# A change to a kernel

A Trainium2 kernel in Tile for eight cores. Each change is traced through the code before it is run; then its result is given, and at the end why.

## The inputs

From the reference program:

~~~python
D_MODEL = 1024
BATCH = 1
SEQ = 1024
DEPTH = 1
CHUNK = 64
N_MEM = 256
EPS = 1e-6
ROPE_THETA = 10000.0
NEG = -1e30
A_HEADS = 4
A_DK = 64
A_DV = 2 * A_DK
A_QK_W = A_HEADS * 2 * A_DK
A_WIDTH = A_HEADS * A_DV
Q_BLOCK = 128
B_HEADS = 8
B_DH = 64
B_WIDTH = B_HEADS * B_DH
B_LEFT_CHUNKS = 8
B_MAX_REL = 256
X_HEADS = 4
X_DH = D_MODEL // X_HEADS
D_FF = -(-(8 * D_MODEL) // (3 * 256)) * 256
OFF_QA = 0
OFF_KA = OFF_QA + A_QK_W
OFF_VA = OFF_KA + A_QK_W
OFF_QB = OFF_VA + A_WIDTH
OFF_KB = OFF_QB + B_WIDTH
OFF_VB = OFF_KB + B_WIDTH
OFF_GA = OFF_VB + B_WIDTH
OFF_GB = OFF_GA + D_MODEL
IN_COLS = OFF_GB + D_MODEL
kernel_name = "hybrid_diffattn_chunkband_memxattn_swiglu"
_drawn_inputs = setup_float32
def setup_float32(seed: int = 0) -> dict:
    key = jax.random.key(0)
    ks = jax.random.split(key, 24)
    nrm = lambda k, shape, sc: jax.random.normal(k, shape, jnp.float32) * sc
    gain = lambda k, shape: 1.0 + 0.05 * jax.random.normal(k, shape, jnp.float32)
    L = DEPTH
    return {
        "x": nrm(ks[0], (BATCH, SEQ, D_MODEL), 1.0),
        "mem": nrm(ks[1], (BATCH, N_MEM, D_MODEL), 1.0),
        "norm_mix_g": gain(ks[2], (L, D_MODEL)),
        "w_in": nrm(ks[3], (L, D_MODEL, IN_COLS), D_MODEL ** -0.5),
        "lam_q1": nrm(ks[4], (L, A_DK), 0.1),
        "lam_k1": nrm(ks[5], (L, A_DK), 0.1),
        "lam_q2": nrm(ks[6], (L, A_DK), 0.1),
        "lam_k2": nrm(ks[7], (L, A_DK), 0.1),
        "subln_g": gain(ks[8], (L, A_DV)),
        "rel_bias": nrm(ks[9], (L, B_HEADS, 2 * B_MAX_REL + 1), 0.1),
        "w_up_a": nrm(ks[10], (L, A_WIDTH, D_MODEL), A_WIDTH ** -0.5),
        "w_up_b": nrm(ks[11], (L, B_WIDTH, D_MODEL), B_WIDTH ** -0.5),
        "w_out": nrm(ks[12], (L, D_MODEL, D_MODEL), D_MODEL ** -0.5),
        "norm_cross_g": gain(ks[13], (L, D_MODEL)),
        "norm_mem_g": gain(ks[14], (L, D_MODEL)),
        "w_cq": nrm(ks[15], (L, D_MODEL, D_MODEL), D_MODEL ** -0.5),
        "w_ckv": nrm(ks[16], (L, D_MODEL, 2 * D_MODEL), D_MODEL ** -0.5),
        "w_co": nrm(ks[17], (L, D_MODEL, D_MODEL), D_MODEL ** -0.5),
        "norm_ffn_g": gain(ks[18], (L, D_MODEL)),
        "w_gate_up": nrm(ks[19], (L, D_MODEL, 2 * D_FF), D_MODEL ** -0.5),
        "w_down": nrm(ks[20], (L, D_FF, D_MODEL), D_FF ** -0.5),
        "norm_final_g": gain(ks[21], (D_MODEL,)),
    }
def setup_float32(seed=0):
    import zlib
    import numpy as np
    out = dict(_drawn_inputs(seed))
    spreads = {}
    factors = {'lam_k1': 4.019,
     'lam_q2': 4.261,
     'rel_bias': 8.0,
     'norm_cross_g': 8.0,
     'norm_mem_g': 7.287,
     'norm_ffn_g': 8.0}
    for name, (base, spread) in spreads.items():
        noise = np.random.default_rng([zlib.crc32(name.encode()), seed]).standard_normal(out[name].shape)
        drawn = base * np.exp(spread * noise) if base else spread * noise
        out[name] = __import__('jax').numpy.asarray(drawn.astype(out[name].dtype))
    for name, factor in factors.items():
        out[name] = (out[name] * factor).astype(out[name].dtype)
    return out
def setup_inputs():
    return {k: jnp.asarray(v).astype(jnp.bfloat16) for k, v in setup_float32(0).items()}
~~~

## The kernel

This version passes the check below. Parts that the changes do not touch are left out, as marked.

~~~python
import numpy as np
import ml_dtypes
from concourse import mybir, bass
I32 = mybir.dt.int32
BF = mybir.dt.bfloat16
H = mybir.dt.float16
FR = mybir.dt.float32r
F32 = mybir.dt.float32
ACTF = mybir.ActivationFunctionType
ALU = mybir.AluOpType
AX = mybir.AxisListType
NEG = -1e30
EPS = 1e-6
LAM_INIT = 0.8 - 0.6
def input_shard_spec():
    return {"rel_bias": (None, ("core_a", "core_b", "hbm"), None)}
def _consts():
    eye = np.eye(128, dtype=np.float32)
    anti = eye[::-1].copy()
    mask = np.zeros((128, 128), np.float32)
    mask[:64, 64:] = NEG
    cm = np.concatenate([eye, anti, mask], axis=1).astype(ml_dtypes.bfloat16)
    inv = 1.0 / (10000.0 ** (np.arange(0, 64, 2, dtype=np.float32) / 64))
    ang = np.arange(1024, dtype=np.float32)[None, :] * inv[:, None]
    c, s = np.cos(ang), np.sin(ang)
    tab = np.stack([np.concatenate([c, c], 0), np.concatenate([s, -s], 0)], axis=1)
    return cm, np.ascontiguousarray(tab).astype(np.float16)
def kernel(tc, ins, outs):
    nc = tc.nc
    G8 = [list(range(8))]
    out = outs[0]
    x, mem, w_in = ins["x"], ins["mem"], ins["w_in"]
    cm_np, tab_np = _consts()
    cm_d = nc.inline_tensor(cm_np, name="cm_const")
    tab_d = nc.inline_tensor(tab_np, name="tab_const")
    def kp(w, n0=None, n1=None):
        a = w[0].rearrange("(k p) n -> p k n", p=128)
        return a if n0 is None else a[:, :, n0:n1]
    P = tc.tile_pool(name="P", bufs=1)
    pp = P.__enter__()
    PS = tc.tile_pool(name="PS", bufs=1, space=bass.MemoryType.PSUM)
    ps = PS.__enter__()
    def big():
        return ps.tile([128, 1024], F32, tag="big", bufs=2, name="big")
    def sm():
        return ps.tile([128, 512], F32, tag="sm", bufs=4, name="sm")
    def pst(dt):
        return ps.tile([128, 1024], dt, tag="sm", bufs=4, name="pst")
    def wtile(name, dt=BF):
        return pp.tile([128, 8, 1024], dt, tag="W", bufs=8, name=name)
    xall = wtile("xall")
    Win = wtile("Win")
    hT = wtile("hT")
    WinB, WinH = Win[:], Win[:].bitcast(H)
    W_qk, W_vv, W_kv = WinH[:, :, 0:256], WinH[:, :, 256:448], WinH[:, :, 704:960]
    W_ups, W_out, W_cq, W_co = (wtile(n) for n in ("W_ups", "W_out", "W_cq", "W_co"))
    CH = [(i * 512, min(512, 2816 - i * 512)) for i in range(6)]
    W_gu = {}
    Gr = pp.tile([128, 8, 256], H, name="Gr")
    yAr = pp.tile([128, 8, 128], H, name="yAr")
    yBr = pp.tile([128, 8, 64], H, name="yBr")
    KVr = pp.tile([128, 8, 512], H, name="KVr")
    rs_all = pp.tile([128, 8, 1], F32, name="rs_all")
    cm = pp.tile([128, 384], BF, name="cm")
    ident, anti, maskA = cm[:, 0:128], cm[:, 128:256], cm[:, 256:384]
    id16 = pp.tile([128, 128], H, name="id16")
    id2 = pp.tile([128, 128], BF, name="id2")
    idr = pp.tile([128, 128], FR, name="idr")
    id2r = pp.tile([128, 128], FR, name="id2r")
    ones = pp.tile([128, 128], H, name="ones")
    onec = pp.tile([128, 1], BF, name="onec")
    grow = pp.tile([32, 128], BF, name="grow")
    gf = pp.tile([128, 4, 8], F32, name="gf")
    gh = pp.tile([128, 8], F32, name="gh")
    xoT = pp.tile([128, 8, 128], BF, name="xoT")
    x1T = pp.tile([128, 8, 128], FR, name="x1T")
    subg = pp.tile([128, 1], BF, name="subg")
    subf = pp.tile([128, 1], F32, name="subf")
# ... lines 79 to 84 stand in the diff
    ep = EP.__enter__()
    tab = ep.tile([64, 2, 1024], H, name="tab")
    rb = ep.tile([128, 1024], H, name="rb")
    x_own = ep.tile([128, 1024], BF, tag="xo", name="x_own")
    rs_own = ep.tile([128, 1], F32, name="rs_own")
    e1 = ep.tile([1, 768], BF, name="e1")
    TB = ep.tile([128, 640], BF, name="TB")
    QA = ep.tile([128, 1024], H, name="QA")
    KA = ep.tile([128, 1024], H, name="KA")
    QB = ep.tile([128, 1024], H, name="QB")
    KB = ep.tile([128, 1024], H, name="KB")
    NMA = ep.tile([128, 8, 65], H, name="NMA")
    NMB = ep.tile([128, 8], H, name="NMB")
    VV = ep.tile([128, 8, 194], H, name="VV")
    yB_s = ep.tile([128, 8, 64], H, name="yB_s")
    mT = ep.tile([128, 8, 256], BF, tag="mg", name="mT")
    mraw = ep.tile([128, 2, 1024], BF, tag="mr", name="mraw")
    rbm = ep.tile([128, 256], H, name="rbm")
    DR = tc.tile_pool(name="DR", bufs=1, space=bass.MemoryType.DRAM)
# ... lines 104 to 158 stand in the diff
        w = pool["s"].tile([128, 3, n], F32, tag="nw", bufs=3, name="nw")
        wi_ = w[:].bitcast(I32)
        nc.vector.tensor_scalar(w[:, 0], m, 256.0 * eps, None, ALU.add)
        nc.vector.tensor_scalar(wi_[:, 1], wi_[:, 0], 1, None, ALU.logical_shift_right)
        nc.vector.tensor_scalar(wi_[:, 1], wi_[:, 1], -1.0, float(0x5F3759DF), ALU.mult, ALU.add)
        for c in (3.0, 12.0):
            dst = w[:, 1] if c == 3.0 else y
            if n == 1:
                nc.vector.scalar_tensor_tensor(w[:, 2], w[:, 1], w[:, 0], w[:, 1], ALU.mult, ALU.mult)
            else:
                nc.vector.tensor_tensor(w[:, 2], w[:, 1], w[:, 1], ALU.mult)
                nc.vector.tensor_tensor(w[:, 2], w[:, 2], w[:, 0], ALU.mult)
            nc.vector.scalar_tensor_tensor(dst, w[:, 2], c, w[:, 1], ALU.subtract, ALU.mult)
    def transp(src, dst, ev):
        p = pst(BF)
        for k in range(8):
# ... lines 175 to 250 stand in the diff
        while c < hi:
            n = min(hi, (c // step + 1) * step)
            yield c, n
            c = n
    def max_A(t):
        w = (t + 1) * 128
        p = big()
        for a, b in pieces(0, w):
            nc.tensor.matmul(p[:, a:b], QA[:, t * 128:(t + 1) * 128], KA[:, a:b], start=True, stop=(b != w))
        nc.tensor.matmul(p[:, w - 128:w], ident, maskA, start=False, stop=True)
        nc.vector.tensor_reduce(NMA[:, t, 64:65], p[:, 0:w], AX.X, ALU.max, negate=True)
    def max_B(t):
        k0 = max(0, t - 4)
        w = (t + 1 - k0) * 128
        p = big()
        for a, b in pieces(0, w):
            nc.tensor.matmul(p[:, a:b], QB[:, t * 128:(t + 1) * 128], KB[:, k0 * 128 + a:k0 * 128 + b], start=True, stop=False)
        for kt in range(k0, t + 1):
            d = t - kt
            o = (kt - k0) * 128
            nc.tensor.matmul(p[:, o:o + 128], TB[:, d * 128:(d + 1) * 128], anti, start=False, stop=(o + 128 == w or (o + 128) % 512 == 0))
        nc.vector.tensor_reduce(NMB[:, t:t + 1], p[:, 0:w], AX.X, ALU.max, negate=True)
    def v_proj(t):
        p = sm()
# ... lines 275 to 304 stand in the diff
        nc.vector.tensor_tensor(KV_s[:, 0:256], p[:, 0:256], rbm[:], ALU.mult)
        p = sm()
        for t in range(2):
            for k in range(8):
                nc.tensor.matmul(p[:, t * 128:(t + 1) * 128], mT[:, k, t * 128:(t + 1) * 128], W_kv[:, k, 128:256], start=(k == 0), stop=(k == 7))
# ... lines 310 to 331 stand in the diff
        for a, b in pieces(0, w):
            nc.tensor.matmul(p[:, a:b], KA[:, kt * 128:(kt + 1) * 128], QA[:, kt * 128 + a:kt * 128 + b], start=True, stop=(a != 0))
        nc.tensor.matmul(p[:, 0:128], maskA, ident, start=False, stop=True)
        nc.scalar.activation(PTA[kt][:, :], p[:, 0:w], ACTF.Exp, scale=0.125)
    def st_B(kt):
        w = 128 * (min(kt + 4, 7) - kt + 1)
        p = big()
        for a, b in pieces(0, w):
            nc.tensor.matmul(p[:, a:b], KB[:, kt * 128:(kt + 1) * 128], QB[:, kt * 128 + a:kt * 128 + b], start=True, stop=False)
            nc.tensor.matmul(p[:, a:b], anti, TB[:, a:b], start=False, stop=True)
        nc.scalar.activation(PTB[kt][:, :], p[:, 0:w], ACTF.Exp, scale=0.125)
    def g_proj(ab, hh):
        hs = slice(hh * 512, hh * 512 + 512)
        p = sm()
        for k in range(8):
# ... lines 347 to 353 stand in the diff
            o = (t - kt) * 128
            nc.tensor.matmul(p[:, 0:129], PTA[kt][:, o:o + 128], VV[:, kt, 0:129], start=(kt == 0), stop=(kt == t))
        rs = ep.tile([128, 1], F32, tag="rs", bufs=4, name="rs")
        nc.vector.reciprocal(rs[:], p[:, 0:1])
        nc.vector.tensor_scalar(yA_s[:, t, :], p[:, 1:129], rs[:], None, ALU.mult)
    def pv_B(t):
        p = sm()
        k0 = max(0, t - 4)
        for kt in range(k0, t + 1):
            o = (t - kt) * 128
            nc.tensor.matmul(p[:, 0:65], PTB[kt][:, o:o + 128], VV[:, kt, 129:194], start=(kt == k0), stop=(kt == t))
        rs = ep.tile([128, 1], F32, tag="rs", bufs=4, name="rs")
        nc.vector.reciprocal(rs[:], p[:, 64:65])
# ... lines 367 to 391 stand in the diff
    load_gu(3)
    DR.__exit__(None, None, None)
    EP.__exit__(None, None, None)
    col.__exit__(None, None, None)
    LP = tc.tile_pool(name="L", bufs=1, reuse_waits="tile")
    lp = LP.__enter__()
    pool["s"] = lp
    every = lp.tile([128, 8, 1024], BF, name="every")
    rs_ev = lp.tile([128, 8, 1], F32, name="rs_ev")
    W_dn = []
    wd = ins["w_down"][0].rearrange("(k p) n -> p k n", p=128)
    def load_dn():
        a = len(W_dn)
        b = min(a + 8, 22)
        w = wtile("W_dn")
        m = (a + b) // 2
        for c, d in ((a, m), (m, b)):
            nc.sync.dma_start(out=w[:, c - a:d - a, :], in_=wd[:, c:d, :])
        W_dn.extend(w[:, i, :] for i in range(b - a))
    l2 = lp.tile([128, 2, 64], F32, name="l2")
    nc.vector.tensor_tensor(l2[:, 0], lamt[:, 0], lamt[:, 1], ALU.mult)
    nc.vector.tensor_tensor(l2[:, 1], lamt[:, 2], lamt[:, 3], ALU.mult)
    nc.vector.tensor_reduce(lam[:, 0:2], l2[:], AX.X, ALU.add)
    nc.scalar.activation(lam[:, 2:4], lam[:, 0:2], ACTF.Exp)
    nc.vector.tensor_tensor(lam[:, 4:5], lam[:, 3:4], lam[:, 2:3], ALU.subtract)
    nc.vector.tensor_scalar(lam[:, 5:6], lam[:, 4:5], -LAM_INIT, None, ALU.add)
    nc.vector.tensor_scalar(subf[:], subg[:], 1.0 - LAM_INIT, None, ALU.mult)
    o32 = lp.tile([128, 4, 128], H, tag="s0", name="o32")
    osq = lp.tile([128, 4, 128], F32, tag="s1", name="osq")
    dgo = lp.tile([128, 4, 128], H, tag="s2", name="dgo")
    yT = lp.tile([128, 8, 128], H, tag="s3", name="yT")
    wtmp = lp.tile([128, 12], F32, name="wtmp")
    yv = yAr[:].rearrange("p (h c) f -> p h c f", c=2)
    nc.vector.scalar_tensor_tensor(o32[:], yv[:, :, 1], lam[:, 5:6], yv[:, :, 0], ALU.mult, ALU.add)
    nc.vector.tensor_tensor(osq[:], o32[:], o32[:], ALU.mult)
    nc.vector.tensor_reduce(wtmp[:, 0:4], osq[:], AX.X, ALU.add)
    nc.vector.tensor_scalar(wtmp[:, 4:8], wtmp[:, 0:4], 2.0, None, ALU.mult)
    rsqrt_(wtmp[:, 8:12], wtmp[:, 4:8], EPS, 4)
    for h in range(4):
        nc.vector.tensor_scalar(dgo[:, h], id16[:], wtmp[:, 8 + h:9 + h], None, ALU.mult)
    pt = sm()
    for h in range(4):
        nc.tensor.matmul(pt[:, h * 128:(h + 1) * 128], o32[:, h, :], dgo[:, h], start=True, stop=True)
    nc.scalar.activation(yT[:, 0:4, :], pt[:].rearrange("p (h f) -> p h f", h=4), ACTF.Copy, scale=subf[:])
    pt = pst(H)
    ybf = yBr[:].rearrange("p r f -> p (r f)")
    for h in range(4):
        nc.tensor.transpose(pt[:, h * 128:(h + 1) * 128], ybf[:, h * 128:(h + 1) * 128], id16[:])
    nc.vector.tensor_copy(yT[:, 4:8, :], pt[:, 0:512].rearrange("p (h f) -> p h f", h=4))
    def v3(ap, k=4):
        return ap.rearrange("p (k f) -> p k f", k=k)
    mgT = lp.tile([128, 8, 128], H, tag="s4", name="mgT")
    m1 = lp.tile([128, 8, 128], H, tag="s5", name="m1")
    m2 = lp.tile([128, 8, 128], H, tag="s6", name="m2")
    pu2 = big(), big()
    for s_ in range(2):
        p = pu2[s_]
        for c in range(8):
            for k in range(4):
                nc.tensor.matmul(p[:, c * 128:(c + 1) * 128], W_ups[:, s_ * 4 + k, c * 128:(c + 1) * 128], yT[:, s_ * 4 + k, :], start=(k == 0), stop=(k == 3))
            step = 4 if s_ == 0 else 2
            if c % step == step - 1:
                c0 = c + 1 - step
                mo = (m1, m2)[s_]
                nc.vector.scalar_tensor_tensor(mo[:, c0:c + 1], Gr[:, c0:c + 1, s_ * 128:(s_ + 1) * 128], 1.0, v3(p[:, c0 * 128:(c + 1) * 128], step), ALU.add, ALU.mult)
                if s_ == 1:
                    nc.vector.tensor_tensor(mgT[:, c0:c + 1], m1[:, c0:c + 1], m2[:, c0:c + 1], ALU.add)
    load_gu(4)
    st = lp.tile([128, 16], F32, name="st")
    def resid(idm, baseT, W, actT, hh, late=(6, 7)):
        p = sm()
        nc.tensor.matmul(p[:], idm, baseT[:, hh * 4:hh * 4 + 4, :], start=True, stop=False)
        ks = [k for k in range(8) if k not in late]
        for grp in (ks, list(late)):
            for c in range(4):
                for k in grp:
                    cc_ = hh * 4 + c
                    nc.tensor.matmul(p[:, c * 128:(c + 1) * 128], W[:, k, cc_ * 128:(cc_ + 1) * 128], actT[:, k, :], start=False, stop=(grp is not ks and c == 3 and k == late[-1]))
        return p
    def after(p, hh, gain, sqs, cps, xg, sq, xT):
        nc.vector.tensor_tensor(xg[:, hh * 4:hh * 4 + 4], v3(p[:]), gain[:, hh * 4:hh * 4 + 4].unsqueeze(2).to_broadcast([128, 4, 128]), ALU.mult)
        nc.scalar.activation(sq[:, hh * 4:hh * 4 + 4], v3(p[:]), ACTF.Square, scale=sqs)
        nc.scalar.activation(xT[:, hh * 4:hh * 4 + 4], v3(p[:]), ACTF.Copy, scale=cps)
    def stats(sq, y):
        p = sm()
        for k in range(8):
            nc.tensor.matmul(p[:, 0:1], sq[:, k, :], onec[:], start=(k == 0), stop=(k == 7))
        rsqrt_(y, p[:, 0:1], EPS)
    xg = lp.tile([128, 8, 128], H, tag="s7", name="xg")
    sq = lp.tile([128, 8, 128], BF, tag="s8", name="sq")
    for hh in range(2):
        p = resid(id2[:], xoT, W_out, mgT, hh)
        after(p, hh, gh, 0.25, 0.5, xg, sq, x1T)
    load_gu(5)
# ... lines 486 to 492 left out
    rc = st[:, 0:1]
    def cq_blocks(cs):
        tl = {c: sm() for c in cs}
        for grp in (range(0, 6), range(6, 8)):
            for c in cs:
                for k in grp:
                    nc.tensor.matmul(tl[c][:, 0:128], W_cq[:, k, c * 128:(c + 1) * 128], xg[:, k, :], start=(k == 0), stop=(k == 7))
        for c in cs:
            if c % 2:
                nc.scalar.copy(qT[:, c, :], tl[c][:, 0:128])
            else:
                nc.vector.tensor_copy(qT[:, c, :], tl[c][:, 0:128])
    def score(h):
        o = h * 256
        for c2 in range(2):
            nc.tensor.matmul(sc[:, o:o + 256], qT[:, h * 2 + c2, :], KVr[:, h * 2 + c2, 0:256], start=(c2 == 0), stop=(c2 == 1))
        nc.vector.tensor_reduce(cmx[:, h:h + 1], sc[:, o:o + 256], AX.X, ALU.max, negate=True)
        nc.vector.tensor_scalar(cmx[:, 4 + h:5 + h], cmx[:, h:h + 1], st[:, 1:2], None, ALU.mult)
        nc.scalar.activation(pc[:, h, :], sc[:, o:o + 256], ACTF.Exp, bias=cmx[:, 4 + h:5 + h], scale=st[:, 1:2], accum_out=cmx[:, 8 + h:9 + h])
        nc.vector.reciprocal(cmx[:, 12 + h:13 + h], cmx[:, 8 + h:9 + h])
        d = lp.tile([128, 128], H, tag="dgh", bufs=2, name="dgh")
        nc.vector.tensor_scalar(d[:], id16[:], cmx[:, 12 + h:13 + h], None, ALU.mult)
        return d
    def attend(h, d):
        pt = sm()
        for m in range(2):
            nc.tensor.matmul(pt[:, m * 128:(m + 1) * 128], pc[:, h, m * 128:(m + 1) * 128], d[:], start=True, stop=True)
        nc.scalar.copy(pT[:, h * 2:h * 2 + 2, :], v3(pt[:, 0:256], 2))
        for c2 in range(2):
            o = (h * 2 + c2) * 128
            for m in range(2):
                nc.tensor.matmul(po[:, o:o + 128], KVr[:, h * 2 + c2, 256 + m * 128:384 + m * 128], pT[:, h * 2 + m, :], start=(m == 0), stop=(m == 1))
        nc.vector.tensor_copy(oT[:, h * 2:h * 2 + 2, :], v3(po[:, h * 256:(h + 1) * 256], 2))
    cq_blocks([0, 1, 2])
    stats(sq, rc)
    nc.vector.tensor_scalar(st[:, 1:2], rc, 1.0 / 16, None, ALU.mult)
    cq_blocks([3])
    d0 = score(0)
    cq_blocks([4, 5])
    d1 = score(1)
    attend(0, d0)
    cq_blocks([6, 7])
    d2 = score(2)
    attend(1, d1)
    d3 = score(3)
    attend(2, d2)
    attend(3, d3)
    load_dn()
    x2T = lp.tile([128, 8, 128], FR, name="x2T")
    xf = lp.tile([128, 8, 128], H, tag="s4", name="xf")
    sq2 = lp.tile([128, 8, 128], BF, tag="s8", name="sq2")
    for hh in range(2):
        p = resid(idr[:], x1T, W_co, oT, hh)
        after(p, hh, gf[:, 3], 0.5, 1.0, xf, sq2, x2T)
    load_dn()
    aT = lp.tile([128, 22, 128], BF, name="aT")
    rbf = lp.tile([128, 128], F32, name="rbf")
    dgf = lp.tile([128, 128], H, name="dgf")
    for j in range(6):
        o, n = CH[j]
        nb = n // 128
        pgu = sm(), sm()
        for u, p in enumerate(pgu):
            for cb in range(nb):
                for k in range(8):
                    nc.tensor.matmul(p[:, cb * 128:(cb + 1) * 128], W_gu[j][:, k, u, cb * 128:(cb + 1) * 128], xf[:, k, :], start=(k == 0), stop=(k == 7))
            if j == 0 and u == 0:
                stats(sq2, st[:, 2:3])
                nc.vector.tensor_scalar(dgf[:], id16[:], st[:, 2:3], None, ALU.mult)
                pb_ = sm()
                nc.tensor.matmul(pb_[:, 0:128], ones[:], dgf[:], start=True, stop=True)
                nc.scalar.copy(rbf[:], pb_[:, 0:128])
        pg, pu = (v3(p[:, 0:n], nb) for p in pgu)
        if j == 0:
            load_dn()
        rbb = rbf[:].unsqueeze(1).to_broadcast([128, nb, 128])
        gs = lp.tile([128, 4, 128], H, tag="gs", bufs=2, name="gs")
        ur = lp.tile([128, 4, 128], BF, tag="ur", bufs=2, name="ur")
        th = lp.tile([128, 4, 128], H, tag="th", bufs=2, name="th")
        sg = lp.tile([128, 4, 128], BF, tag="sg", bufs=2, name="sg")
        nc.vector.tensor_tensor(gs[:, 0:nb], pg, rbb, ALU.mult)
        nc.scalar.activation(th[:, 0:nb], gs[:, 0:nb], ACTF.Tanh, scale=0.5)
# ... lines 575 to 580 stand in the diff
    for hh in range(2):
        cs = slice(hh * 512, hh * 512 + 512)
        for k in range(22):
            nc.tensor.matmul(p3[:, cs], aT[:, k, :], W_dn[k][:, cs], start=(k == 0), stop=(k == 21))
            if k == 8:
# ... lines 586 to 601 stand in the diff
~~~

## The check

Each version is built for the chip and then run in the instruction-level simulator with its race detector on. The run must end, and the outputs must be finite and agree with the reference within bounds. A version can fail by a data race, a semaphore race, a deadlock, NaN or inf, wrong values, a read of memory that it has not written, or a refusal by the build. The simulator fills memory that was never written with NaN and refuses most reads of bytes that still belong to an earlier tile. Tile gives a tile its slot at its first write; tiles of one tag take their slots in the order in which the code first writes them, while other ready work may be reordered; a deadlock over slots is found when the kernel is built.

## Change 1, to the kernel above

~~~diff
--- before.py
+++ after.py
@@ -79,6 +79,9 @@
     gfin = pp.tile([128, 1024], BF, name="gfin")
     lamt = pp.tile([128, 4, 64], BF, name="lamt")
     lam = pp.tile([128, 8], F32, name="lam")
+    EN = mybir.EngineType
+    MS = tc.manual_schedule(engines={EN.PE, EN.Activation, EN.DVE, EN.SP})
+    MS.__enter__()
     col = tc.collective(replica_groups=G8, shared_outs=[rs_all[:], Gr[:], yAr[:], yBr[:], KVr[:]], sems=5)
     cc = col.__enter__()
     EP = tc.tile_pool(name="E", bufs=1)
@@ -104,55 +107,44 @@
     dr = DR.__enter__()
     extd = dr.tile([1, 768], BF, name="extd")
     gated = dr.tile([8, 16], H, name="gated")
+    gate32 = dr.tile([1, 1], F32, name="gate32")
     pid_a = nc.scalar.partition_id()
     nc.scalar.dma_start(out=x_own[:], in_=x[0, bass.ds(pid_a * 128, 128), :])
-    nc.scalar.dma_start(out=cm[:], in_=cm_d[:, :])
-    for t in range(4):
+    nc.gpsimd.dma_start(out=cm[:], in_=cm_d[:, :])
+    for i, n in enumerate(["norm_mix_g", "norm_mem_g", "norm_cross_g", "norm_ffn_g"]):
+        nc.gpsimd.dma_start(out=grow[i * 8:(i + 1) * 8, :], in_=ins[n][0].rearrange("(k p) -> k p", p=128))
+    nc.gpsimd.dma_start(out=e1[:, 0:384], in_=ins["rel_bias"][0, :, 129:513])
+    nc.gpsimd.dma_start(out=tab[:], in_=tab_d[:, :, :])
+    for t in range(3):
         nc.sync.dma_start(out=xall[:, t, :], in_=x[0, t * 128:(t + 1) * 128, :])
     pid = nc.sync.partition_id()
+    nc.sync.dma_start(out=xall[:, 3, :], in_=x[0, 384:512, :])
     wi = w_in[0].rearrange("(k p) n -> p k n", p=128)
     for i, off in enumerate([0, 1536, 512, 2048]):
         nc.sync.dma_start(out=WinB[:, :, i * 64:(i + 1) * 64], in_=wi[:, :, bass.ds(pid * 64 + off, 64)])
-    for t in range(4, 8):
-        nc.sync.dma_start(out=xall[:, t, :], in_=x[0, t * 128:(t + 1) * 128, :])
-    for i, n in enumerate(["norm_mix_g", "norm_mem_g", "norm_cross_g", "norm_ffn_g"]):
-        nc.scalar.dma_start(out=grow[i * 8:(i + 1) * 8, :], in_=ins[n][0].rearrange("(k p) -> k p", p=128))
-    nc.scalar.dma_start(out=e1[:, 0:384], in_=ins["rel_bias"][0, :, 129:513])
-    nc.scalar.dma_start(out=tab[:], in_=tab_d[:, :, :])
-    nc.sync.dma_start(out=WinB[:, :, 256:384], in_=wi[:, :, bass.ds((pid // 2) * 128 + 1024, 128)])
-    nc.sync.dma_start(out=WinB[:, :, 384:448], in_=wi[:, :, bass.ds(pid * 64 + 2560, 64)])
-    wk = ins["w_ckv"][0].rearrange("(k p) n -> p k n", p=128)
-    for t in range(2):
-        nc.sync.dma_start(out=mraw[:, t, :], in_=mem[0, t * 128:(t + 1) * 128, :])
-    nc.sync.dma_start(out=WinB[:, :, 704:832], in_=wk[:, :, bass.ds(pid * 128, 128)])
-    nc.sync.dma_start(out=WinB[:, :, 832:960], in_=wk[:, :, bass.ds(pid * 128 + 1024, 128)])
-    nc.sync.dma_start(out=WinB[:, :, 448:576], in_=wi[:, :, bass.ds(pid * 128 + 3072, 128)])
-    nc.sync.dma_start(out=WinB[:, :, 576:704], in_=wi[:, :, bass.ds(pid * 128 + 4096, 128)])
-    nc.sync.dma_start(out=W_ups[:, 0:4, :], in_=kp(ins["w_up_a"]))
-    nc.sync.dma_start(out=W_ups[:, 4:8, :], in_=kp(ins["w_up_b"]))
     def load_w(W, n):
-        for a in (0, 4):
-            nc.sync.dma_start(out=W[:, a:a + 4, :], in_=kp(ins[n])[:, a:a + 4, :])
-    load_w(W_out, "w_out")
-    load_w(W_cq, "w_cq")
-    load_w(W_co, "w_co")
+        for a in (0, 2, 4, 6):
+            nc.sync.dma_start(out=W[:, a:a + 2, :], in_=kp(ins[n])[:, a:a + 2, :])
     def load_gu(j):
         o, n = CH[j]
         W_gu[j] = wtile(f"W_gu{j}").rearrange("p k (u n) -> p k u n", u=2)
         for u in range(2):
-            nc.sync.dma_start(out=W_gu[j][:, :, u, 0:n], in_=kp(ins["w_gate_up"], u * 2816 + o, u * 2816 + o + n))
-    load_gu(0)
+            for a in (0, 4):
+                nc.sync.dma_start(out=W_gu[j][:, a:a + 4, u, 0:n], in_=kp(ins["w_gate_up"], u * 2816 + o, u * 2816 + o + n)[:, a:a + 4])
+    epst = pp.tile([128, 2], F32, name="epst")
+    nc.vector.memset(ones[:], 1.0)
+    nc.vector.memset(onec[:], 1.0)
+    nc.vector.memset(epst[:, 0:1], EPS)
+    nc.vector.memset(epst[:, 1:2], 4 * EPS)
     nc.vector.memset(QA[:], 0.0)
     nc.vector.memset(KA[:], 0.0)
     nc.vector.memset(QB[:], 0.0)
     nc.vector.memset(KB[:], 0.0)
-    nc.vector.memset(KA[64:65, :], 1.0)
-    nc.vector.memset(KB[0:1, :], 1.0)
+    nc.gpsimd.memset(KA[64:65, :], 1.0)
+    nc.gpsimd.memset(KB[0:1, :], 1.0)
     nc.vector.memset(NMA[:], 0.0)
     nc.vector.memset(VV[:, :, 0:1], 1.0)
     nc.vector.memset(VV[:, :, 193:194], 1.0)
-    nc.vector.memset(ones[:], 1.0)
-    nc.vector.memset(onec[:], 1.0)
     nc.vector.tensor_copy(id16[:], ident)
     pool = {"s": ep}
     def rsqrt_(y, m, eps, n=1):
@@ -175,76 +167,109 @@
             nc.tensor.transpose(p[:, k * 128:(k + 1) * 128], src[:, k * 128:(k + 1) * 128], ident)
         pr = p[:].rearrange("p (k f) -> p k f", k=8)
         if ev == "both":
-            nc.scalar.copy(dst[:, 0:4, :], pr[:, 0:4])
-            nc.vector.tensor_copy(dst[:, 4:8, :], pr[:, 4:8])
+            nc.scalar.copy(dst[:, 0:3, :], pr[:, 0:3])
+            nc.vector.tensor_copy(dst[:, 3:8, :], pr[:, 3:8])
         else:
             nc.scalar.copy(dst[:, :, :], pr)
     junk = ep.tile([128, 1024], BF, tag="junk", bufs=1, name="junk")
-    ms0 = ep.tile([128, 4], F32, name="ms0")
-    nc.scalar.activation(junk[:], x_own[:], ACTF.Square, scale=0.5, accum_out=ms0[:, 0:1])
-    rsqrt_(rs_own[:], ms0[:, 0:1], EPS)
-    inc = cc.remote_dma_broadcast_einops(rs_all[:], rs_own[:], remote_sem=cc.sems[4], repeat="R p f -> S p R f")
-    cc.wait_inc(cc.sems[4], inc, acquire=[rs_all[:]])
-    pg_ = sm()
-    nc.tensor.matmul(pg_[:, 0:32], grow[:], ident[0:32, 0:32], start=True, stop=True)
-    nc.vector.tensor_copy(gf[:].rearrange("p a k -> p (a k)"), pg_[:, 0:32])
-    for k in range(8):
-        nc.vector.tensor_scalar(W_qk[:, k], WinB[:, k, 0:256], gf[:, 0, k:k + 1], None, ALU.mult)
+    ms0 = ep.tile([128, 8], F32, name="ms0")
+    nc.scalar.activation(ms0[:, 7:8], epst[:, 1:2], ACTF.Sqrt)
+    p = sm()
+    nc.tensor.matmul(p[:, 0:32], grow[:], ident[0:32, 0:32], start=True, stop=True)
+    pgf = p
     pqk = []
-    for half in range(2):
-        for t in range(half * 4, half * 4 + 4):
-            transp(xall[:, t, :], hT[:, :, t * 128:(t + 1) * 128], "both")
+    dgs = ep.tile([128, 8, 128], H, tag="ys", name="dgs")
+    def proj(half):
         hs = slice(half * 512, half * 512 + 512)
         p = big()
         pqk.append(p)
         for blk in range(2):
             for k in range(8):
                 nc.tensor.matmul(p[:, blk * 512:(blk + 1) * 512], W_qk[:, k, blk * 128:(blk + 1) * 128], hT[:, k, hs], start=(k == 0), stop=(k == 7))
-    load_gu(1)
-    dgs = ep.tile([128, 8, 128], H, tag="ys", name="dgs")
+    for t in range(3):
+        transp(xall[:, t, :], hT[:, :, t * 128:(t + 1) * 128], "both")
+        if t == 0:
+            nc.vector.tensor_copy(gf[:].rearrange("p a k -> p (a k)"), pgf[:, 0:32])
+            nc.vector.tensor_copy(e1[:, 384:768], e1[:, 383:384].to_broadcast([1, 384]))
+            nc.vector.tensor_scalar(e1[:], e1[:], 8.0, None, ALU.mult)
+    nc.scalar.activation(junk[:], x_own[:], ACTF.Square, scale=1.0 / 32, accum_out=ms0[:, 0:1])
+    nc.scalar.activation(ms0[:, 1:2], ms0[:, 0:1], ACTF.Sqrt, bias=epst[:, 0:1])
+    nc.vector.reciprocal(rs_own[:], ms0[:, 1:2])
+    inc = cc.remote_dma_broadcast_einops(rs_all[:], rs_own[:], remote_sem=cc.sems[4], repeat="R p f -> S p R f")
+    cc.wait_inc(cc.sems[4], inc, acquire=[rs_all[:]])
+    nc.sync.dma_start(out=gate32[0:1, 0:1], in_=rs_own[0:1, :])
+    for t in range(4, 8):
+        nc.sync.dma_start(out=xall[:, t, :], in_=x[0, t * 128:(t + 1) * 128, :])
+    nc.sync.dma_start(out=WinB[:, :, 256:384], in_=wi[:, :, bass.ds((pid // 2) * 128 + 1024, 128)])
+    nc.sync.dma_start(out=WinB[:, :, 384:448], in_=wi[:, :, bass.ds(pid * 64 + 2560, 64)])
+    nc.sync.dma_start(out=extd[:], in_=e1[:])
+    wk = ins["w_ckv"][0].rearrange("(k p) n -> p k n", p=128)
+    for t in range(2):
+        nc.sync.dma_start(out=mraw[:, t, :], in_=mem[0, t * 128:(t + 1) * 128, :])
+    ea = extd[:]
+    nc.sync.dma_start(out=TB[:], in_=bass.AP(tensor=ea.tensor, offset=ea.offset, ap=[[1, 128], [1, 640]]))
+    nc.sync.dma_start(out=WinB[:, :, 704:832], in_=wk[:, :, bass.ds(pid * 128, 128)])
+    nc.sync.dma_start(out=WinB[:, :, 832:960], in_=wk[:, :, bass.ds(pid * 128 + 1024, 128)])
+    nc.sync.dma_start(out=WinB[:, :, 448:576], in_=wi[:, :, bass.ds(pid * 128 + 3072, 128)])
+    nc.sync.dma_start(out=WinB[:, :, 576:704], in_=wi[:, :, bass.ds(pid * 128 + 4096, 128)])
+    for i, n in enumerate(["w_up_a", "w_up_b"]):
+        for a in (0, 2):
+            nc.sync.dma_start(out=W_ups[:, i * 4 + a:i * 4 + a + 2, :], in_=kp(ins[n])[:, a:a + 2, :])
+    load_w(W_out, "w_out")
+    load_w(W_cq, "w_cq")
+    load_w(W_co, "w_co")
+    transp(xall[:, 3, :], hT[:, :, 384:512], "both")
+    for k in range(8):
+        nc.vector.tensor_scalar(W_qk[:, k], WinB[:, k, 0:256], gf[:, 0, k:k + 1], None, ALU.mult)
+    proj(0)
+    for t in range(4, 6):
+        transp(xall[:, t, :], hT[:, :, t * 128:(t + 1) * 128], "both")
     for t in range(8):
         nc.vector.tensor_scalar(dgs[:, t], id16[:], rs_all[:, t], None, ALU.mult)
+    for t in range(6, 8):
+        transp(xall[:, t, :], hT[:, :, t * 128:(t + 1) * 128], "both")
+    load_gu(0)
+    load_gu(1)
     for hh in range(2):
         p = sm()
         nc.tensor.matmul(p[:], ones[:], dgs[:, hh * 4:hh * 4 + 4, :], start=True, stop=True)
         nc.scalar.copy(rb[:, hh * 512:(hh + 1) * 512], p[:])
-    for hh in range(2):
-        hs = slice(hh * 512, hh * 512 + 512)
-        rbb = rb[0:64, hs].unsqueeze(1).to_broadcast([64, 2, 512])
-        nc.vector.tensor_tensor(tab[:, :, hs], tab[:, :, hs], rbb, ALU.mult)
+    proj(1)
     cosT, sinT = tab[:, 0], tab[:, 1]
     for half in range(2):
         hs = slice(half * 512, half * 512 + 512)
+        rbb = rb[0:64, hs].unsqueeze(1).to_broadcast([64, 2, 512])
+        nc.vector.tensor_tensor(tab[:, :, hs], tab[:, :, hs], rbb, ALU.mult)
         for blk, (A, B) in enumerate([(QA, QB), (KA, KB)]):
             p = pqk[half][:, blk * 512:(blk + 1) * 512]
             r1 = ep.tile([64, 512], H, tag="r1", bufs=1, name="r1")
             r2 = ep.tile([64, 512], H, tag="r2", bufs=1, name="r2")
+            nc.scalar.copy(B[64:128, hs], p[64:128, :])
             nc.vector.tensor_tensor(r1[:], p[0:64, :], cosT[:, hs], ALU.mult)
             nc.vector.tensor_tensor(r2[0:32, :], p[32:64, :], sinT[32:64, hs], ALU.mult)
             nc.vector.tensor_tensor(r2[32:64, :], p[0:32, :], sinT[0:32, hs], ALU.mult)
             nc.gpsimd.tensor_tensor(A[0:64, hs], r1[:], r2[:], ALU.add)
-            nc.vector.tensor_tensor(B[64:128, hs], p[64:128, :], rb[64:128, hs], ALU.mult)
-    nc.vector.tensor_copy(e1[:, 384:768], e1[:, 383:384].to_broadcast([1, 384]))
-    nc.vector.tensor_scalar(e1[:], e1[:], 8.0, None, ALU.mult)
-    nc.gpsimd.dma_start(out=extd[:], in_=e1[:])
-    ea = extd[:]
-    nc.gpsimd.dma_start(out=TB[:], in_=bass.AP(tensor=ea.tensor, offset=ea.offset, ap=[[1, 128], [1, 640]]))
+        if half == 0:
+            for k in range(8):
+                nc.scalar.activation(W_vv[:, k], WinB[:, k, 256:448], ACTF.Copy, scale=gf[:, 0, k:k + 1])
+    for B in (QB, KB):
+        for half in range(2):
+            hs = slice(half * 512, half * 512 + 512)
+            nc.gpsimd.tensor_tensor(B[64:128, hs], B[64:128, hs], rb[64:128, hs], ALU.mult)
+    for k in range(8):
+        nc.gpsimd.tensor_scalar(WinH[:, k, 704:960], WinB[:, k, 704:960], gf[:, 1, k:k + 1], None, ALU.mult)
+    for k in range(8):
+        nc.gpsimd.tensor_scalar(WinH[:, k, 448:704], WinB[:, k, 448:704], gf[:, 0, k:k + 1], None, ALU.mult)
     nc.gpsimd.memset(TB[0:64, 0:64], NEG)
     nc.gpsimd.memset(TB[64:128, 576:640], NEG)
+    nc.gpsimd.tensor_copy(idr[:], ident)
+    nc.gpsimd.tensor_scalar(id2r[:], ident, 2.0, None, ALU.mult)
+    nc.gpsimd.tensor_scalar(id2[:], ident, 2.0, None, ALU.mult)
+    nc.gpsimd.tensor_scalar(gh[:], gf[:, 2, :], 0.5, None, ALU.mult)
     nc.gpsimd.dma_start(out=subg[:], in_=ins["subln_g"][0].rearrange("(p o) -> p o", o=1))
     for i, n in enumerate(["lam_q1", "lam_k1", "lam_q2", "lam_k2"]):
         nc.gpsimd.dma_start(out=lamt[:, i, :], in_=ins[n][0:1, :].to_broadcast([128, 64]))
     nc.gpsimd.dma_start(out=gfin[:], in_=ins["norm_final_g"].rearrange("(o d) -> o d", o=1).to_broadcast([128, 1024]))
-    nc.gpsimd.tensor_copy(idr[:], ident)
-    nc.gpsimd.tensor_scalar(id2r[:], ident, 2.0, None, ALU.mult)
-    nc.gpsimd.tensor_scalar(id2[:], ident, 2.0, None, ALU.mult)
-    nc.gpsimd.tensor_scalar(gh[:], gf[:, 2, :], 0.5, None, ALU.mult)
-    for k in range(8):
-        nc.gpsimd.tensor_scalar(WinH[:, k, 256:448], WinB[:, k, 256:448], gf[:, 0, k:k + 1], None, ALU.mult)
-    for k in range(8):
-        nc.gpsimd.tensor_scalar(WinH[:, k, 704:960], WinB[:, k, 704:960], gf[:, 1, k:k + 1], None, ALU.mult)
-    for k in range(8):
-        nc.gpsimd.tensor_scalar(WinH[:, k, 448:704], WinB[:, k, 448:704], gf[:, 0, k:k + 1], None, ALU.mult)
     PTA = [ep.tile([128, 1024 - 128 * kt], H, name=f"PTA{kt}") for kt in range(8)]
     def pieces(lo, hi, step=512):
         c = lo
@@ -275,30 +300,36 @@
         for k in range(8):
             nc.tensor.matmul(p[:, 0:192], hT[:, k, t * 128:(t + 1) * 128], W_vv[:, k, :], start=(k == 0), stop=(k == 7))
         nc.scalar.activation(VV[:, t, 1:193], p[:, 0:192], ACTF.Copy, scale=rs_all[:, t])
-    for hq in range(2):
-        for t in range(hq * 4, hq * 4 + 4):
-            v_proj(t)
-            max_A(t)
-    for hq in range(2):
+    def aug_A(hq):
         p = sm()
         for i in range(4):
             t = hq * 4 + i
             nc.tensor.matmul(p[0:65, i * 128:(i + 1) * 128], NMA[:, t, :], ident, start=True, stop=True)
         nc.scalar.copy(QA[64:65, hq * 512:(hq + 1) * 512], p[64:65, :])
-    for t in range(2):
-        nc.scalar.activation(junk[:], mraw[:, t, :], ACTF.Square, scale=0.5, accum_out=ms0[:, t + 1:t + 2])
+    def aug_B(hq):
+        p = sm()
+        for i in range(4):
+            t = hq * 4 + i
+            nc.tensor.matmul(p[0:1, i * 128:(i + 1) * 128], NMB[:, t:t + 1], ident, start=True, stop=True)
+        nc.scalar.copy(QB[0:1, hq * 512:(hq + 1) * 512], p[0:1, :])
     yA_s = ep.tile([128, 8, 128], H, tag="ys", name="yA_s")
     rsm = ep.tile([128, 2], F32, name="rsm")
+    dgm = ep.tile([128, 2, 128], H, name="dgm")
+    def mem_stats():
+        for t in range(2):
+            nc.scalar.activation(junk[:], mraw[:, t, :], ACTF.Square, scale=1.0 / 32, accum_out=ms0[:, t + 2:t + 3])
+        nc.scalar.activation(ms0[:, 4:6], ms0[:, 2:4], ACTF.Sqrt, bias=epst[:, 0:1])
+        nc.vector.reciprocal(rsm[:], ms0[:, 4:6])
+        for t in range(2):
+            nc.vector.tensor_scalar(dgm[:, t], id16[:], rsm[:, t:t + 1], None, ALU.mult)
+    def mem_T():
+        for t in range(2):
+            transp(mraw[:, t, :], mT[:, :, t * 128:(t + 1) * 128], "act")
+        p = sm()
+        nc.tensor.matmul(p[:, 0:256], ones[:], dgm[:], start=True, stop=True)
+        nc.scalar.copy(rbm[:], p[:, 0:256])
     def mem_kv():
         KV_s = ep.tile([128, 512], H, tag="xo", name="KV_s")
-        rsqrt_(rsm[:], ms0[:, 1:3], EPS, 2)
-        dgm = ep.tile([128, 2, 128], H, name="dgm")
-        for t in range(2):
-            nc.vector.tensor_scalar(dgm[:, t], id16[:], rsm[:, t:t + 1], None, ALU.mult)
-            transp(mraw[:, t, :], mT[:, :, t * 128:(t + 1) * 128], "act")
-        p = sm()
-        nc.tensor.matmul(p[:, 0:256], ones[:], dgm[:], start=True, stop=True)
-        nc.scalar.copy(rbm[:], p[:, 0:256])
         p = sm()
         for k in range(8):
             nc.tensor.matmul(p[:, 0:256], W_kv[:, k, 0:128], mT[:, k, :], start=(k == 0), stop=(k == 7))
@@ -310,22 +341,26 @@
             nc.scalar.activation(KV_s[:, 256 + t * 128:384 + t * 128], p[:, t * 128:(t + 1) * 128], ACTF.Copy, scale=rsm[:, t:t + 1])
         inc = cc.remote_dma_broadcast_einops(KVr[:], KV_s[:], remote_sem=cc.sems[3], repeat="R p f -> S p R f")
         cc.wait_inc(cc.sems[3], inc, acquire=[KVr[:]])
-    for t in range(8):
-        max_B(t)
-        if t == 1:
-            transp(x_own, xoT, "act")
-        if t == 3:
-            mem_kv()
-    for hq in range(2):
-        p = sm()
-        for i in range(4):
-            t = hq * 4 + i
-            nc.tensor.matmul(p[0:1, i * 128:(i + 1) * 128], NMB[:, t:t + 1], ident, start=True, stop=True)
-        nc.scalar.copy(QB[0:1, hq * 512:(hq + 1) * 512], p[0:1, :])
-    G_s = ep.tile([128, 8, 256], H, tag="mg", name="G_s")
-    PTB3 = ep.tile([128, 3, 640], H, tag="mr", name="PTB_lo")
-    PTB = [PTB3[:, kt, :] for kt in range(3)]
-    PTB += [ep.tile([128, 128 * (min(kt + 4, 7) - kt + 1)], H, name=f"PTB{kt}") for kt in range(3, 8)]
+    for t in range(4):
+        v_proj(t)
+    mem_stats()
+    for t in range(4):
+        v_proj(4 + t)
+        max_A(t)
+    mem_T()
+    transp(x_own, xoT, "act")
+    nc.scalar.activation(ms0[:, 6:7], epst[:, 1:2], ACTF.Exp)
+    for t in range(4, 8):
+        max_A(t)
+    aug_A(0)
+    aug_A(1)
+    PTB = []
+    def PTB_tiles():
+        lo = ep.tile([128, 3, 640], H, tag="mr", name="PTB_lo")
+        PTB.extend(lo[:, kt, :] for kt in range(3))
+        PTB.extend(ep.tile([128, 128 * (min(kt + 4, 7) - kt + 1)], H, name=f"PTB{kt}") for kt in range(3, 8))
+        G.append(ep.tile([128, 8, 256], H, tag="mg", name="G_s"))
+    G = []
     def st_A(kt):
         w = 1024 - kt * 128
         p = big()
@@ -347,7 +382,7 @@
             nc.tensor.matmul(p[:], WinH[:, k, 448 + ab * 128:576 + ab * 128], hT[:, k, hs], start=(k == 0), stop=(k == 7))
         gt = ep.tile([128, 512], H, tag="gt", bufs=1, name="gt")
         nc.vector.tensor_tensor(gt[:], p[:], rb[:, hs], ALU.mult)
-        nc.scalar.activation(G_s[:, hh * 4:hh * 4 + 4, ab * 128:(ab + 1) * 128], gt[:].rearrange("p (s f) -> p s f", s=4), ACTF.Tanh, scale=0.5)
+        nc.scalar.activation(G[0][:, hh * 4:hh * 4 + 4, ab * 128:(ab + 1) * 128], gt[:].rearrange("p (s f) -> p s f", s=4), ACTF.Tanh, scale=0.5)
     def pv_A(t):
         p = sm()
         for kt in range(t + 1):
@@ -367,25 +402,25 @@
         nc.vector.tensor_scalar(yB_s[:, t, :], p[:, 0:64], rs[:], None, ALU.mult)
     for kt in range(8):
         st_A(kt)
-        if kt >= 4:
-            pv_A(kt - 4)
+        max_B(kt)
+        if kt == 2:
+            mem_kv()
+    aug_B(0)
+    aug_B(1)
+    PTB_tiles()
     for kt in range(8):
         st_B(kt)
-        if kt < 4:
-            pv_A(kt + 4)
-        if kt == 3:
-            inc = cc.remote_dma_broadcast_einops(yAr[:], yA_s[:], remote_sem=cc.sems[1], rearrange="R p S f -> S p R f")
-            cc.wait_inc(cc.sems[1], inc, acquire=[yAr[:]])
-        if kt >= 4:
-            pv_B(kt - 4)
-    for t in range(4, 8):
+        pv_A(kt)
+    inc = cc.remote_dma_broadcast_einops(yAr[:], yA_s[:], remote_sem=cc.sems[1], rearrange="R p S f -> S p R f")
+    cc.wait_inc(cc.sems[1], inc, acquire=[yAr[:]])
+    for t in range(8):
         pv_B(t)
     inc = cc.remote_dma_broadcast_einops(yBr[:], yB_s[:], remote_sem=cc.sems[2], rearrange="R p S f -> S p R f")
     cc.wait_inc(cc.sems[2], inc, acquire=[yBr[:]])
     for hh in range(2):
         for ab in range(2):
             g_proj(ab, hh)
-    inc = cc.remote_dma_broadcast_einops(Gr[:], G_s[:], remote_sem=cc.sems[0], rearrange="R p S f -> S p R f")
+    inc = cc.remote_dma_broadcast_einops(Gr[:], G[0][:], remote_sem=cc.sems[0], rearrange="R p S f -> S p R f")
     cc.wait_inc(cc.sems[0], inc, acquire=[Gr[:]])
     nc.sync.dma_start(out=gated[:, :], in_=Gr[0:1, :, 0:16])
     load_gu(2)
@@ -575,6 +610,7 @@
         nc.vector.tensor_tensor(ur[:, 0:nb], pu, rbb, ALU.mult)
         nc.vector.scalar_tensor_tensor(sg[:, 0:nb], th[:, 0:nb], 1.0, gs[:, 0:nb], ALU.add, ALU.mult)
         nc.vector.tensor_tensor(aT[:, j * 4:j * 4 + nb], sg[:, 0:nb], ur[:, 0:nb], ALU.mult)
+    nc.scalar.activation(st[:, 8:9], epst[:, 1:2], ACTF.Sqrt)
     p3 = big()
     ms3 = lp.tile([128, 4], F32, name="ms3")
     jk = lp.tile([128, 512], BF, tag="s3", name="jk")
@@ -586,16 +622,17 @@
                 for c in range(4):
                     cb = hh * 4 + c
                     nc.tensor.matmul(p3[:, cb * 128:(cb + 1) * 128], x2T[:, cb, :], id2r[:], start=False, stop=False)
-        nc.scalar.activation(jk[:], p3[:, cs], ACTF.Square, scale=0.25, accum_out=ms3[:, hh:hh + 1])
+        nc.scalar.activation(jk[:], p3[:, cs], ACTF.Square, scale=1.0 / 64, accum_out=ms3[:, hh:hh + 1])
     nc.vector.tensor_tensor(ms3[:, 2:3], ms3[:, 0:1], ms3[:, 1:2], ALU.add)
-    rsqrt_(ms3[:, 3:4], ms3[:, 2:3], EPS)
-    nc.vector.tensor_scalar(ms3[:, 3:4], ms3[:, 3:4], 0.5, None, ALU.mult)
+    nc.scalar.activation(ms3[:, 3:4], ms3[:, 2:3], ACTF.Sqrt, scale=4.0, bias=epst[:, 1:2])
+    nc.vector.reciprocal(ms3[:, 3:4], ms3[:, 3:4])
     yo = lp.tile([128, 1024], BF, tag="s5", name="yo")
     nc.vector.scalar_tensor_tensor(yo[:], p3[:], ms3[:, 3:4], gfin[:], ALU.mult, ALU.mult)
     with tc.collective(replica_groups=G8, shared_outs=[every[:]], sems=1) as c2:
         inc = c2.remote_dma_broadcast_einops(every[:], yo[:], remote_sem=c2.sems[0], repeat="R p f -> S p R f")
         c2.wait_inc(c2.sems[0], inc, acquire=[every[:]])
     nc.sync.dma_start(out=out[0].rearrange("(r p) f -> p r f", r=8), in_=every[:])
+    MS.__exit__(None, None, None)
     LP.__exit__(None, None, None)
     PS.__exit__(None, None, None)
     P.__exit__(None, None, None)
~~~

### Trace

1. The diff in order:
   - Lines 79-84: `manual_schedule` on PE, Activation, DVE and SP; no buffers.
   - Loads: new DRAM tile `gate32`; `cm`, `grow`, `e1`, `tab` move to gpsimd; `load_w`, `load_gu`, `W_ups` loads are split; most SP loads move later; new `epst` [128,2]; `ones`/`onec` memsets move; two row memsets go to gpsimd.
   - Start: `transp` splits 3/5; `ms0` widens to 8 columns; Square/Sqrt/reciprocal replace `rsqrt_`; `proj` split; `tab`, `QB`, `KB` scaling moves; `W_vv` scaling goes to ACT; `extd`/`TB` DMAs go to SP.
   - Middle: `aug_A`, `aug_B`, `mem_stats`, `mem_T`, `PTB_tiles`, list `G`; new order of `max_B`, `st_A`, `mem_kv`, `pv_A`.
   - Tail: Sqrt warm-up into `st[:, 8:9]`; final norm by Sqrt and reciprocal; `MS.__exit__`.

2. Does in-order SP stall on something behind it? SP issues `xall` 0..2, then `xall[:, 3]`, four Win slices, then `gate32` from `rs_own`. `rs_own` needs ACT's Square and Sqrt, which follow the copies of `transp` 0..2. Those need `xall` 0..2, `cm`, and the first PE matmul on `grow`; both constants come by gpsimd DMA, and gpsimd is not in the manual set. Next SP items: `xall` 4..7, `extd` from `e1`. The `e1` scaling stands in the `t == 0` branch, before any DVE wait on a later SP load. PE's next `transp(xall[:, 3, :]...)` has its load ahead of the gate. No cycle.

3. Tag "W", 8 slots: `xall`, `Win`, `hT`, `W_ups`, `W_out`, `W_cq`, `W_co` take seven, `W_gu0` the eighth. `load_gu(1)` needs `xall` back; its last read is `transp` t=7, written before `load_gu(0)`. On SP only `gated`, later loads and the output store stand behind it. `load_gu(2)` and `load_gu(3)` need Win and hT, last read by `g_proj`, which stands earlier. `load_gu(4)` follows the `W_ups` matmuls, `load_gu(5)` `W_out`, the first `load_dn` `W_cq`, the second `W_co`, the third the j=0 reads of `W_gu[0]`. Program order satisfies each one.

4. PSUM. `big` has 2 slots: `pqk[0]` from `proj(0)`, `pqk[1]` from `proj(1)`; the next user is `max_A(0)`, after the rope loop has read both. In the `st_A(kt)`, `max_B(kt)` loop, ACT's Exp frees one and DVE's reduce the other: kt=0, kt=2 (with `mem_kv` on sm) and kt=7 all alternate. `sm` has 4: `pgf` is one, `transp(0)` a second, and `pgf` is drained right after `transp(0)`. At FFN j=0 the first-write order is `pgu[0]`, stats, `pb_`, `pgu[1]`: four slots, and the stats slot is free for j=1. ACT and DVE both read the transpose bank in "both"; Tile orders same-bank accesses of two engines. No deadlock.

5. Does DVE wait on `rs_all` for ever? `dgs` reads `rs_all`. The broadcast's source `rs_own` is made by an earlier DVE reciprocal with no remote dependence, so every core can send. PE's `ones` x `dgs` matmul and ACT's `rb` copy follow. The `e1` write and both `transp` 4, 5 copies are ahead of it. It ends when all cores have sent.

6. Norm scales. Old: 0.25·sum x² = 256·mean; `rsqrt_` forms w0 = 256(mean+eps), and its Newton steps give (w0y²−3)y = −2y', then 16y'', hence 1/sqrt(mean+eps). New: Square with 1/32 sums x²/1024 = mean; Sqrt with bias `epst[:, 0:1]`, then reciprocal: the same. `rsm`: `ms0[:, 2:4]` to 4:6, same. Final: `p3` = 2·x3, since `sg` is twice silu and `id2r` doubles the residual. Scale 1/64 gives 4·sum x²/4096 = mean; Sqrt(4·mean + 4·EPS), reciprocal = 0.5/sqrt(mean+eps). Old code multiplied by 0.5. Equal.
   The Trainium skill's page on ScalarE activation LUTs measures sqrt at 58 ULP on [1,2), far below bf16 rounding. Its accuracy caution is about Rsqrt and Reciprocal on that engine; the reciprocal here is on Vector. All biases are written by memset before use.

7. Rope and row fills. ACT copies `B[64:128, hs]` unscaled, then gpsimd multiplies in place by `rb[64:128, hs]`; all three operands start at partition 64 in SBUF, so gpsimd touches no PSUM. Raw values are of order one, safe in fp16. `tab` is scaled for half 0 before half 0 uses it, and for half 1 likewise, on DVE. gpsimd's `KA[64:65]` and `KB[0:1]` memsets overlap the DVE zero memsets; Tile's access history orders write after write.
   `W_vv` on ACT converts bf16 to fp16 in the same bytes element by element, before any `v_proj`; equal-sized elements do not overtake each other.

8. Does augmentation precede a maximum? All `max_A` 0..3 and 4..7 precede `aug_A(0)`, so `QA[64]` is zero while maxima are taken. `max_B` 0..7 precede `aug_B`, with `QB[0]` zero. `st_A` follows `aug_A`, `st_B` follows `aug_B`. The missing early `pv_A` calls reappear: kt = 0..7 in the `st_B` loop, after all PTA exist. The `yAr` send follows `pv_A(7)`, `yBr` follows `pv_B(7)`.

9. Shared tags. "xo": `x_own` is last read by `transp(x_own, xoT, "act")`, before `mem_kv` writes `KV_s`. "mr": `mraw` is last read in `mem_T`, before `PTB_lo`. "mg": `mT` is last read in `mem_kv` at kt=2; `G[0]` is first written in `g_proj`. "ys": `dgs` is read before `yA_s`. `G` is bound before `PTB_tiles()` runs; widths for kt 0..2 are 5·128 = 640, matching. No stale read.

10. `extd` to `TB` through a hand-built AP, now on SP. The Trainium skill's DMA page says one queue does not order a write and a later read, so the old gpsimd pair also depended on a tracked semaphore. The AP still carries `ea.tensor`, the tensor just written, so the edge rests on the tensor and not on the queue. The two `TB` memsets on gpsimd come after it and before `max_B`.

11. Space. P: the W tag is 131072 B and the other tiles bring it to 158272; `epst` adds 32 padded = 158304. E: fixed tiles to `rbm` 33152; `junk`, `ms0`, `ys`, `r1`, `r2` 6176; PTA 9216; `rsm` and `dgm` 544; PTB3..7 3840; `gt` and `rs` 1152: about 54080. Total about 212384 against about 208 KiB. The old E also held tag "nw", 3·32 = 96 B, now unused there, so the peak falls by 64. L grows only by P's 32 B; its remaining tiles are in left-out lines, so that total cannot be formed. `epst` is a new tag of P made after E was entered; nothing printed forbids or promises that.

12. Remaining operands. `gate32` is [1,1] F32 from `rs_own[0:1, :]`, same dtype, inside the open DR pool. `W_ups` slices 0:2 and 2:4 cover four k blocks twice. `st[:, 8:9]` is inside 16 columns. Warm-up outputs `ms0` 6 and 7 are never read. Split `xall` and Win loads together cover every region read.

13. No fault follows from the printed lines. The riskiest new access is the SP gate on `rs_own` with in-order engines, closed by `xall[:, 3, :]` and the qk weights being loaded ahead of it and by `e1` being scaled at `t == 0`. The residual doubt is builder treatment of the manual schedule and the late `epst` tag. The forecast is a pass.

Verdict before the run: it passes the check (chance of passing: 80 in 100).

### Result

The version passed the check.

## Why change 1 passed

A near version read memory that it had not written, or went out of bounds:

~~~text
concourse.bass_interp.WorkerFailure: Worker process crashed during simulation: 1 (exit code 1), 2 (exit code 1), 3 (exit code 1), 5 (exit code 1), 6 (exit code 1), 7 (exit code 1), 8 (exit code 1)
Worker 1 raised RuntimeError: Attempt to read data for sbuf tensor rs_own_140 (id: 38) accessed memory that's uninitialized
(The other workers' errors are in this exception's `raised`, and on stderr.)
~~~

From that version to this one:

~~~diff
--- before.py
+++ after.py
@@ -123,28 +123,7 @@
     for i, off in enumerate([0, 1536, 512, 2048]):
         nc.sync.dma_start(out=WinB[:, :, i * 64:(i + 1) * 64], in_=wi[:, :, bass.ds(pid * 64 + off, 64)])
-    nc.sync.dma_start(out=gate32[0:1, 0:1], in_=rs_own[0:1, :])
-    for t in range(4, 8):
-        nc.sync.dma_start(out=xall[:, t, :], in_=x[0, t * 128:(t + 1) * 128, :])
-    nc.sync.dma_start(out=WinB[:, :, 256:384], in_=wi[:, :, bass.ds((pid // 2) * 128 + 1024, 128)])
-    nc.sync.dma_start(out=WinB[:, :, 384:448], in_=wi[:, :, bass.ds(pid * 64 + 2560, 64)])
-    nc.sync.dma_start(out=extd[:], in_=e1[:])
-    wk = ins["w_ckv"][0].rearrange("(k p) n -> p k n", p=128)
-    for t in range(2):
-        nc.sync.dma_start(out=mraw[:, t, :], in_=mem[0, t * 128:(t + 1) * 128, :])
-    ea = extd[:]
-    nc.sync.dma_start(out=TB[:], in_=bass.AP(tensor=ea.tensor, offset=ea.offset, ap=[[1, 128], [1, 640]]))
-    nc.sync.dma_start(out=WinB[:, :, 704:832], in_=wk[:, :, bass.ds(pid * 128, 128)])
-    nc.sync.dma_start(out=WinB[:, :, 832:960], in_=wk[:, :, bass.ds(pid * 128 + 1024, 128)])
-    nc.sync.dma_start(out=WinB[:, :, 448:576], in_=wi[:, :, bass.ds(pid * 128 + 3072, 128)])
-    nc.sync.dma_start(out=WinB[:, :, 576:704], in_=wi[:, :, bass.ds(pid * 128 + 4096, 128)])
     def load_w(W, n):
         for a in (0, 2, 4, 6):
             nc.sync.dma_start(out=W[:, a:a + 2, :], in_=kp(ins[n])[:, a:a + 2, :])
-    for i, n in enumerate(["w_up_a", "w_up_b"]):
-        for a in (0, 2):
-            nc.sync.dma_start(out=W_ups[:, i * 4 + a:i * 4 + a + 2, :], in_=kp(ins[n])[:, a:a + 2, :])
-    load_w(W_out, "w_out")
-    load_w(W_cq, "w_cq")
-    load_w(W_co, "w_co")
     def load_gu(j):
         o, n = CH[j]
@@ -219,4 +198,25 @@
     inc = cc.remote_dma_broadcast_einops(rs_all[:], rs_own[:], remote_sem=cc.sems[4], repeat="R p f -> S p R f")
     cc.wait_inc(cc.sems[4], inc, acquire=[rs_all[:]])
+    nc.sync.dma_start(out=gate32[0:1, 0:1], in_=rs_own[0:1, :])
+    for t in range(4, 8):
+        nc.sync.dma_start(out=xall[:, t, :], in_=x[0, t * 128:(t + 1) * 128, :])
+    nc.sync.dma_start(out=WinB[:, :, 256:384], in_=wi[:, :, bass.ds((pid // 2) * 128 + 1024, 128)])
+    nc.sync.dma_start(out=WinB[:, :, 384:448], in_=wi[:, :, bass.ds(pid * 64 + 2560, 64)])
+    nc.sync.dma_start(out=extd[:], in_=e1[:])
+    wk = ins["w_ckv"][0].rearrange("(k p) n -> p k n", p=128)
+    for t in range(2):
+        nc.sync.dma_start(out=mraw[:, t, :], in_=mem[0, t * 128:(t + 1) * 128, :])
+    ea = extd[:]
+    nc.sync.dma_start(out=TB[:], in_=bass.AP(tensor=ea.tensor, offset=ea.offset, ap=[[1, 128], [1, 640]]))
+    nc.sync.dma_start(out=WinB[:, :, 704:832], in_=wk[:, :, bass.ds(pid * 128, 128)])
+    nc.sync.dma_start(out=WinB[:, :, 832:960], in_=wk[:, :, bass.ds(pid * 128 + 1024, 128)])
+    nc.sync.dma_start(out=WinB[:, :, 448:576], in_=wi[:, :, bass.ds(pid * 128 + 3072, 128)])
+    nc.sync.dma_start(out=WinB[:, :, 576:704], in_=wi[:, :, bass.ds(pid * 128 + 4096, 128)])
+    for i, n in enumerate(["w_up_a", "w_up_b"]):
+        for a in (0, 2):
+            nc.sync.dma_start(out=W_ups[:, i * 4 + a:i * 4 + a + 2, :], in_=kp(ins[n])[:, a:a + 2, :])
+    load_w(W_out, "w_out")
+    load_w(W_cq, "w_cq")
+    load_w(W_co, "w_co")
     transp(xall[:, 3, :], hT[:, :, 384:512], "both")
     for k in range(8):
~~~

The place that could most easily break is the SP gate, `nc.sync.dma_start(out=gate32[0:1, 0:1], in_=rs_own[0:1, :])`. Tile takes dependencies from accesses in the order in which the code writes them, so a read written above its writer gets no edge from that writer.

In the passing version the line stands below `nc.vector.reciprocal(rs_own[:], ms0[:, 1:2])`, so the DMA waits for the reciprocal. In the near version the same line stood right after the four `WinB` slice loads, above every write of `rs_own`. The message names exactly that tile: "sbuf tensor rs_own_140" read while "uninitialized". The code and the message decide this.

The block moved along with it has the same dependence: `nc.sync.dma_start(out=extd[:], in_=e1[:])` now stands below the copy into `e1[:, 384:768]` and the scaling by 8.0. In the near version it stood above both, so it would have taken `e1` unscaled and half unwritten; the run stopped at `rs_own` first.

Moving the block down does not close a cycle on SP: `xall` 0 to 3 and the qk slices are issued ahead of the gate, and `rs_own` needs only `x_own`, `epst` and earlier work.

On a chip. No chip run of this version is shown, and a pass in the simulator leaves that open.

The trace in hindsight. Step 2 decided it, with step 10 for `extd`: the gate's data and the earlier loads were traced to writers above them.

The count in step 11 holds: P's printed tiles, small ones padded to 32 bytes, come to 27200 B beside the 131072 B of W, so 158272, and 158304 with `epst`. Step 6 is incomplete in "Its accuracy caution is about Rsqrt and Reciprocal on that engine": the Trainium skill's page on ScalarE activation LUTs also flags the loose 65536 ULP budget of sqrt and says to verify its error.

The pass settles the doubts over the manual schedule and the late `epst` tag for the build and simulator only. Step 11 rested the L total on left-out lines; step 10's claim that the AP carries the tensor's dependence was a reading of the code, which the pass supports.

To carry over. When a DMA is added or moved as a gate on a tile, check that the tile's writer stands above it in the code, since Tile draws the wait only from accesses already written, and check the loads moved with it likewise.
